# Four transformer blocks with mixed attention branches, feed-forward layers and final norm

A Trainium2 kernel in Tile, and a series of changes to it. Each change is traced through the code, then its result is given.

The kernel runs 512 tokens of width 1024 through four blocks, with the residual held in four SBUF tiles `k.x[t]`. Weights arrive as blocks of up to 1024 columns through `Stream`: `load` brings one into a `wr` slot, `prep` splits it into a high and a low F32R part in `wh` and `wl`, and `get` hands the parts to the matmuls. `pre_norm` squares, scales and transposes each token tile into `k.hh` and `k.hl`, and projections add three F32R products per weight tile in PSUM banks tagged `b0` to `b7`. Attention jobs compute scores, softmax weights, transposed weights and value products, with `Blocks` handing out 42 small and 3 large SBUF tags. Tracked reads, writes and slot releases order the engines, and `in_order` adds explicit edges in the opening of `even` and around a few sync-queue loads.

## The inputs

The reference program's inputs, by name, type and shape:

~~~text
x: float32 [1, 512, 1024]
rel_bias: float32 [32, 20]
even_norm1: float32 [1, 1024]
even_w_in: float32 [1, 1024, 3072]
diff_lambda: float32 [1, 4, 64]
diff_subln: float32 [1, 128]
even_w_out: float32 [1, 1024, 1024]
odd_norm1: float32 [1, 1024]
odd_w_in: float32 [1, 1024, 1984]
mla_q_norm: float32 [1, 256]
mla_w_uq: float32 [1, 256, 768]
mla_kv_norm: float32 [1, 128]
mla_w_ukv: float32 [1, 128, 1024]
odd_w_out: float32 [1, 1024, 1024]
ffn_norm: float32 [2, 1024]
ffn_w_in: float32 [2, 1024, 5632]
ffn_conv_w: float32 [2, 3, 2816]
ffn_conv_b: float32 [2, 2816]
ffn_w_out: float32 [2, 2816, 1024]
final_norm: float32 [1024]
norm_mix_pre_2: float32 [2, 1024]
norm_mix_post_2: float32 [2, 1024]
norm_ffn_pre_2: float32 [2, 1024]
norm_ffn_post_2: float32 [2, 1024]
w_in_2: float32 [2, 1024, 5888]
b_gate_2: float32 [2, 3072]
qk_norm_q_2: float32 [2, 64]
qk_norm_k_2: float32 [2, 64]
w_pool_2: float32 [2, 4, 128, 128]
pool_scale_2: float32 [2, 512]
rpb_2: float32 [2, 8, 15, 31]
w_branch_2: float32 [2, 3, 512, 1024]
w_out_2: float32 [2, 1024, 1024]
w_up_2: float32 [2, 1024, 5632]
conv_w_2: float32 [2, 3, 5632]
conv_b_2: float32 [2, 5632]
w_down_2: float32 [2, 2816, 1024]
~~~

## The kernel

This version passes the check below. Parts that the changes do not touch are left out, as marked.

~~~python
import math
from collections import deque
from contextlib import ExitStack, contextmanager
import numpy as np
import concourse.bass as bass
from concourse import mybir
F32 = mybir.dt.float32
F32R = mybir.dt.float32r
AF = mybir.ActivationFunctionType
ALU = mybir.AluOpType
PSUM = bass.MemoryType.PSUM
DRAM = bass.MemoryType.DRAM
P, S, D, NT, KT = 128, 512, 1024, 4, 8
FF, FM = 2816, 22
NEG = -1e30
EPS = 1e-6
CH = 1024
RAW, HB = 3, 4
NBLK = 42
NB8 = 3
MERGE1 = [("g", 0), ("u", 0), ("g", 1), ("u", 1), ("g", 2), ("u", 2), ("u", 3), ("g", 3), ("w", 0), ("g", 4),
          ("z", 0), ("z", 2), ("g", 5), ("z", 4), ("g", 6), ("g", 7), ("z", 6)]
ORDER = mybir.DependencyInfo(mybir.DependencyClass.NoSync, mybir.DependencyReason.DATA)
PE, ACT, DVE, SP = (getattr(mybir.EngineType, n) for n in ("PE", "Activation", "DVE", "SP"))
def _kt(w, k0, nk, c0, nc):
    return w[k0 * P:(k0 + nk) * P, c0:c0 + nc].reshape(nk, P, nc).transpose(1, 0, 2).reshape(P, nk * nc)
def weight_plan(I):
    out = []
    def add(key, a, scale=1.0):
        out.append((key, scale, a))
    def tcols(key, w, c0, scale=1.0):
        add(key, _kt(w, 0, w.shape[0] // P, c0, P), scale)
    def rows(key, w):
        for kt in range(w.shape[0] // P):
            add((key, kt), _kt(w, kt, 1, 0, D))
    def ffn(l, wi, wo, first, second):
        for m in range(FM):
            tcols((l, "up0", m), wi, first + m * P)
            tcols((l, "up1", m), wi, second + m * P)
        rows((l, "down"), wo)
    w = I["even_w_in"][0]
    for c in range(4):
        add(("e", "va", c), _kt(w, 2 * c, 2, 1024, 512))
    for c in range(4):
        add(("e", "vd", c), _kt(w, 2 * c, 2, 2560, 512))
# ... lines 46 to 87 left out
    for l in range(2):
        w = I["w_in_2"][l]
        z = I["w_branch_2"][l]
        L = 2 + l
# ... lines 92 to 130 left out
COLS = {}
# ... lines 132 to 152 left out
def constants():
    C = {}
# ... lines 155 to 179 left out
    C["qrope"] = np.concatenate([np.tile(cos.T.astype(np.float32), (2, 1)) * sc,
                                 np.tile(sin.T.astype(np.float32), (2, 1)) * sc], axis=1).astype(np.float32)
# ... lines 182 to 206 left out
class Blocks:
# ... lines 208 to 210 left out
    def get(self, dt=F32, shape=None):
        tag = self.free.popleft()
        self.n += 1
        name = f"{self.prefix}_{self.n}"
        t = self.pool.tile(shape or self.shape, dt, name=name, tag=tag, bufs=1)
        self.tag[id(t)] = (tag, t)
        return t
    def put(self, *tiles):
        for t in tiles:
            tag, _ = self.tag.pop(id(t))
            self.free.append(tag)
class Stream:
    def __init__(self, k, w, plan):
        self.k, self.w, self.plan = k, w, plan
        self.loaded = self.prepped = self.lo = self.hi = 0
        self.raw, self.parts = {}, {}
    def load(self):
        i = self.loaded
        raw = self.k.sb.tile([P, CH], F32, name=f"wr{i}", tag="wr", bufs=RAW)
        n = self.plan[i][2]
        self.k.nc.sync.dma_start(raw[:, :n], self.w[i, :, :n])
        self.raw[i] = raw
        self.loaded += 1
    def prep(self):
        i = self.prepped
        nc = self.k.nc
        key, scale, n = self.plan[i]
        while self.loaded <= i:
            self.load()
        raw = self.raw.pop(i)
        hi = self.k.sb.tile([P, CH], F32R, name=f"wh{i}", tag="wh", bufs=HB)
        lo = self.k.sb.tile([P, CH], F32R, name=f"wl{i}", tag="wl", bufs=HB)
        if scale == 1.0:
            nc.scalar.copy(hi[:, :n], raw[:, :n])
            nc.vector.tensor_sub(lo[:, :n], raw[:, :n], hi[:, :n].bitcast(F32))
        else:
            nc.scalar.activation(hi[:, :n], raw[:, :n], AF.Copy, scale=scale)
            nc.vector.scalar_tensor_tensor(lo[:, :n], raw[:, :n], scale, hi[:, :n].bitcast(F32),
                                           op0=ALU.mult, op1=ALU.subtract)
        self.parts[i] = (hi, lo)
        self.prepped += 1
        while self.loaded < min(self.prepped + RAW, len(self.plan)):
            self.load()
    def get(self, *keys, ahead=HB):
        for i in range(self.lo, self.hi):
            self.parts.pop(i)
        self.lo, self.hi = self.hi, self.hi + len(keys)
        for j, key in enumerate(keys):
            assert self.plan[self.lo + j][0] == key, (self.plan[self.lo + j][0], key)
        while self.prepped < min(self.lo + ahead, len(self.plan)):
            self.prep()
        return [self.parts[i] for i in range(self.lo, self.hi)]
NEED = object()
class Kernel:
    def __init__(self, tc, a, plan, sb, ps, dram):
        self.tc, self.nc, self.a, self.sb, self.ps, self.dram = tc, tc.nc, a, sb, ps, dram
        self.ws = Stream(self, a["w"], plan)
        self.blk = Blocks(sb, "k", NBLK, [P, S])
        self.b8 = Blocks(sb, "e", NB8, [P, 2048])
        self.uid = 0
        self.flip = 0
    def bank(self, i):
        self.uid += 1
        return self.ps.tile([P, S], F32, name=f"b{i}_{self.uid}", tag=f"b{i}", bufs=1)
    def dbank(self):
        self.dturn = (getattr(self, "dturn", -1) + 1) % 3
        return self.bank((0, 1, 7)[self.dturn])
    def small(self, w=1):
        self.uid += 1
        return self.sb.tile([P, 16], F32, name=f"s{self.uid}", tag="sm", bufs=40)[:, :w]
    def const(self, name, shape, dt=F32):
        return self.sb.tile(shape, dt, name=name, tag=name, bufs=1)
    def row(self, src, off, n):
        return bass.AP(tensor=src.tensor, offset=src.offset + off, ap=[[0, P], [1, n]])
    @contextmanager
    def in_order(self, *engines):
        cur = self.nc.cur_bb
        before = {id(i) for i in cur.bb.instructions}
        yield
        assert self.nc.cur_bb is cur
        last = {}
        for i in cur.bb.instructions:
            if i.engine not in engines:
                continue
            if id(i) not in before and i.engine in last:
                self.tc.add_manual_dep(i, last[i.engine].name, ORDER, reason="in_order")
            last[i.engine] = i
    def mm3(self, out, sh, sl, mh, ml, start, stop):
        mm = self.nc.tensor.matmul
        mm(out, sl, mh, start=start, stop=False)
        mm(out, sh, ml, start=False, stop=False)
        mm(out, sh, mh, start=False, stop=stop)
    def products(self, out, pairs):
        for i, (s, m) in enumerate(pairs):
            self.nc.tensor.matmul(out, s, m, start=i == 0, stop=i == len(pairs) - 1)
    def stack(self, qh, ql, kh=None, kl=None):
        h, g = slice(0, 64), slice(64, P)
        dma = lambda o, i: self.nc.sync.dma_start(o.bitcast(F32), i.bitcast(F32))
        qb = self.blk.get(F32R)
        keys = []
        for part in (kh, kl):
            if part is not None:
                kb = self.blk.get(F32R)
                dma(kb[h], part[g])
                dma(kb[g], part[g])
                dma(part[g], part[h])
                keys.append((part, kb))
        dma(qb[g], qh[g])
        dma(qb[h], ql[g])
        dma(qh[g], ql[h])
        self.blk.put(ql)
        return [qh, qb] + [z for pair in keys for z in pair]
    def stacked(self, store, hd, c, w):
        q, kh, kl = store[hd], store[2 + hd], store[4 + hd]
        return [(q[:, c], kl[:, w]), (q[:, c], kh[:, w])]
    def split(self, hi, lo, src):
        self.nc.scalar.copy(hi, src)
        self.nc.vector.tensor_sub(lo, src, hi.bitcast(F32))
    def evac(self, out, src):
        self.flip ^= 1
        if self.flip:
            self.nc.vector.tensor_copy(out, src)
        else:
            self.nc.scalar.copy(out, src)
    def rstd(self, ss, inv):
# ... lines 336 to 339 left out
        return r
    def pre_norm(self, gsrc, goff, queue=None):
        nc = self.nc
        e = self.b8.get()
        grow = e[:, :D]
        (queue or nc.sync).dma_start(grow, self.row(gsrc, goff, D))
        hb = self.b8.get()
        hs = [hb[:, :D], hb[:, D:]]
        ss = {}
        def sumsq(t):
            s = self.small()
            nc.scalar.activation(e[:, D:], self.x[t], AF.Square, accum_out=s)
            ss[t] = s
        def scale(t):
            r = self.rstd(ss.pop(t), 1.0 / D)
            nc.vector.scalar_tensor_tensor(hs[t % 2], self.x[t], r, grow, op0=ALU.mult, op1=ALU.mult)
        def turn(t):
            for half in range(2):
                b = self.bank(2 * t + half)
                for j in range(4):
                    c = (4 * half + j) * P
                    nc.tensor.transpose(b[:, j * P:(j + 1) * P], hs[t % 2][:, c:c + P], self.ident)
                src = b.rearrange("p (k q) -> p k q", k=4)
                dst = (slice(None), slice(4 * half, 4 * half + 4), slice(t * P, (t + 1) * P))
                self.split(self.hh[dst], self.hl[dst], src)
        def end():
            self.b8.put(e, hb)
        def first(t):
            sumsq(t)
        def second(t):
            scale(t)
        self.junk = e[:, D:]
        return [first, second, turn], end
    def staged(self, stages, fill=None, pre=None):
        n, done = len(stages), 0
        for s in range(NT + n - 1):
            if pre and s < NT:
                pre(s)
            for k in range(n - 1, -1, -1):
                if 0 <= s - k < NT:
                    stages[k](s - k)
            if fill and s >= NT - 1:
                while done < min(s - n + 1, NT):
                    fill(done)
                    done += 1
        while fill and done < NT:
            fill(done)
            done += 1
    def t_tile(self, out, part, nk, c0, hh, hl, start=True, stop=True, cols=slice(0, S), width=P):
        wh, wl = part
        for j in range(nk):
            c = c0 + j * width
            self.mm3(out[:, cols], wh[:, c:c + P], wl[:, c:c + P], hh(j)[:, cols], hl(j)[:, cols],
                     start and j == 0, stop and j == nk - 1)
    def r_tile(self, out, part, t, kts, n, c0=0, start=True, stop=True, hh=None, hl=None):
        wh, wl = part
        for i, kt in enumerate(kts):
            sh = hh(kt) if hh else self.hh[:, kt]
            sl = hl(kt) if hl else self.hl[:, kt]
            sh, sl = sh[:, t * P:(t + 1) * P], sl[:, t * P:(t + 1) * P]
            c = c0 + i * n
            self.mm3(out[:, :n], sh, sl, wh[:, c:c + n], wl[:, c:c + n],
                     start and i == 0, stop and i == len(kts) - 1)
    def h_hi(self, j):
        return self.hh[:, j]
    def h_lo(self, j):
        return self.hl[:, j]
    def row_proj(self, keys, lh, ll, hold, stages, fill, ahead=None):
        n = len(keys)
        banks = [self.bank(i) for i in range(8)]
# ... lines 410 to 420 left out
        def some(t, i0, i1):
            for halves in (((0, 1),) if fill else ((0,), (1,))):
                for i in range(i0, i1):
                    kt = n - hold + i
                    one(t, kt, parts[i], kt == 0, kt == n - 1, halves)
        def first(t):
            some(t, 1, hold)
            if ahead and t == NT - 1:
# ... lines 429 to 436 left out
    def weave(self, dense, attn, gap):
# ... lines 438 to 440 left out
        while d_live or a_live:
# ... lines 442 to 468 left out
            stuck = 0 if moved else stuck + 1
            assert stuck < 3, "dense work and attention wait for each other"
    def attention(self, jobs):
        seq = [(j, u) for j in jobs for u in range(len(j.units))]
# ... lines 473 to 494 left out
class Job:
    PAIR = [[(0, 3, 0, 512)], [(0, 0, 0, 128), (0, 2, 128, 384)], [(0, 1, 0, 256)], [(1, 1, 0, 256)],
            [(1, 0, 0, 128), (1, 2, 128, 384)], [(1, 3, 0, 512)]]
    ONE = [[(0, 3, 0, 512)], [(0, 0, 0, 128), (0, 2, 128, 384)], [(0, 1, 0, 256)]]
    def __init__(self, k, units, qk, table, out, ready, begin, tail):
        self.k, self.units, self.qk, self.table, self.out = k, units, qk, table, out
        self.ready, self._begin, self._tail = ready, begin, tail
        self.st = {}
        self.pt = {}
    def begin(self):
        self._begin(self)
    def tail(self):
# ... lines 507 to 528 left out
    def weights(self, u):
# ... lines 530 to 534 left out
        for i, (hd, t, off, w) in enumerate(self.units[u]):
            nc.vector.tensor_scalar(s[:, off:off + w], s[:, off:off + w], r[:, i:i + 1], None, op0=ALU.mult)
    def turn(self, u):
        k, nc = self.k, self.k.nc
        s, _ = self.st.pop(u)
        k.tflip = 1 - getattr(k, "tflip", 0)
        b = k.bank(4 + k.tflip)
        for hd, t, off, w in self.units[u]:
            if hd not in self.pt:
                self.pt[hd] = k.b8.get()
            for j in range(w // P):
                c = off + j * P
                nc.tensor.transpose(b[:, c:c + P], s[:, c:c + P], k.ident)
        for hd, t, off, w in self.units[u]:
            pt = self.pt[hd].rearrange("p (j q) -> p j q", j=4)
            k.evac(pt[:, 0:w // P, t * P:(t + 1) * P], b[:, off:off + w].rearrange("p (j q) -> p j q", q=P))
        k.blk.put(s)
class DiffJob(Job):
# ... lines 553 to 579 left out
    def weights(self, u):
# ... lines 581 to 594 left out
        k.blk.put(s1)
    def turn(self, u):
        k, nc = self.k, self.k.nc
        ts = self.units[u]
        s = self.st.pop(u)[0][0]
        k.tflip = 1 - getattr(k, "tflip", 0)
        b = k.bank(4 + k.tflip)
        if 0 not in self.pt:
            self.pt[0] = k.b8.get()
        pt = self.pt[0].rearrange("p (j q) -> p j q", j=4)
        w = sum((t + 1) * P for t in ts)
        for c in range(0, w, P):
            nc.tensor.transpose(b[:, c:c + P], s[:, c:c + P], k.ident)
        off = 0
        for t in ts:
            n = (t + 1) * P
            k.evac(pt[:, 0:t + 1, t * P:(t + 1) * P], b[:, off:off + n].rearrange("p (j q) -> p j q", q=P))
            off += n
        k.blk.put(s)
# ... lines 614 to 617 left out
class Block1:
    def __init__(self, k):
        self.k = k
    def tables(self):
        k, nc, a = self.k, self.k.nc, self.k.a
        self.brev = k.dram.tile([20, 640], F32, name="brev")
        b = k.b8.get()
        rel, oh, mk = b[:32, 0:20], b[:32, 32:672], b[:20, 704:1344]
        o = b[:20, 1376:2016]
        nc.gpsimd.dma_start(rel, a["rel_bias"])
        nc.gpsimd.dma_start(oh, a["onehot"])
        nc.gpsimd.dma_start(mk, a["relmask"])
        for i, (c, n) in enumerate(((0, 512), (512, 128))):
            bk = k.bank(6 + i)
            nc.tensor.matmul(bk[:20, :n], rel, oh[:, c:c + n], start=True, stop=True)
            nc.vector.tensor_add(o[:, c:c + n], bk[:20, :n], mk[:, c:c + n])
        nc.sync.dma_start(self.brev, o)
        k.b8.put(b)
    def table(self, h):
        t = self.k.blk.get()
        src = self.brev
        self.k.nc.sync.dma_start(t, bass.AP(tensor=src.tensor, offset=src.offset + h * 640, ap=[[1, P], [1, S]]))
        return t
    def qk_proj(self, key, p, store, flip=True):
        k, nc = self.k, self.k.nc
        got = []
        for i, nm in enumerate("qk"):
            part, = k.ws.get((key, nm, p))
            b = k.dbank()
            for j in range(KT):
                k.t_tile(b, (part[0][:, j * P:], part[1][:, j * P:]), 1, 0, lambda _: k.hh[:, j], lambda _: k.hl[:, j],
                         j == 0, j == KT - 1)
                yield 650
            hi, lo = k.blk.get(F32R), k.blk.get(F32R)
            if nm == "q" and flip:
                nc.scalar.copy(rev(hi), tiles(b))
                nc.vector.tensor_sub(rev(lo), tiles(b), rev(hi).bitcast(F32))
            else:
                k.split(hi, lo, b)
            got += [hi, lo]
        store[p] = k.stack(*got)
    def heads64(self, store, p):
        def qk(hd, t, n):
            return self.k.stacked(store[p], hd, slice(t * P, (t + 1) * P), slice(0, n))
        return qk
    def pair_tail(self, V, col, store, p, tabs, out, kt, unflip=True):
        k, nc = self.k, self.k.nc
        def tail(job):
            def values():
                b = k.bank(6)
                for j in range(NT):
                    for hd in (1, 0):
                        pt = tiles4(job.pt[hd])
                        nc.tensor.matmul(b[64 * hd:64 * hd + 64, j * P:], V[j][:, col(hd):col(hd) + 64],
                                         pt[:, j, j * P:], start=j == 0, stop=j == NT - 1)
                hi, lo = k.blk.get(F32R), k.blk.get(F32R)
                nc.scalar.copy(rev(hi), tiles(b))
                nc.vector.tensor_sub(rev(lo), tiles(b), rev(hi).bitcast(F32))
                out[kt] = (hi, lo)
                k.b8.put(job.pt[0], job.pt[1])
            return [values]
        return tail
    def start(self):
        self.first = self.k.pre_norm(self.k.a["even_norm1"], 0)
    def even(self):
        k, nc, a = self.k, self.k.nc, self.k.a
        (square, scale, turn), end = self.first
        Va, Vd = {}, {}
        parts, vb = [], {}
        def fill(t, c):
            if c == 0:
                vb[t] = k.bank(2 * t)
            k.r_tile(vb[t], parts[c], t, (2 * c, 2 * c + 1), S, start=c == 0, stop=c == 3)
        def begin():
            vb[0] = k.bank(0)
            wh, wl = parts[0]
            h, g = [k.hh[:, j, :P] for j in range(2)], [k.hl[:, j, :P] for j in range(2)]
            w, v = [wh[:, :S], wh[:, S:]], [wl[:, :S], wl[:, S:]]
            pairs = list(zip(h, w)) + list(zip(h, v)) + list(zip(g, w))
            for i, (st, mv) in enumerate(pairs):
                nc.tensor.matmul(vb[0], st, mv, start=i == 0, stop=False)
        with k.in_order(PE, ACT, DVE):
            square(0)
            scale(0)
            k.ws.prep()
            square(1)
            turn(0)
            k.ws.prep()
            parts.extend(k.ws.get(*[("e", "va", c) for c in range(2)], ahead=2))
            scale(1)
            begin()
            square(2)
            turn(1)
            fill(0, 1)
            scale(2)
            fill(1, 0)
            fill(1, 1)
            square(3)
            turn(2)
            scale(3)
            k.ws.prep()
            fill(2, 0)
            fill(2, 1)
            turn(3)
            k.ws.prep()
            nc.scalar.copy(k.identr, k.ident)
            fill(3, 0)
            fill(3, 1)
        end()
        self.vrest("e", "va", 2, vb, Va)
        vb = {t: k.bank(2 * t + 1) for t in range(NT)}
        self.vrest("e", "vd", 0, vb, Vd)
        with k.in_order(SP):
            self.lam()
            nc.sync.dma_start(k.cols, a["cols"])
        self.tables()
        at, n = COLS[2, "bg"]
        nc.vector.tensor_scalar(k.cols[:, at:at + 2 * n], k.cols[:, at:at + 2 * n], 0.5, None, op0=ALU.mult)
        store, out, tabs = {}, {}, {}
        def begin(p):
            def f(job):
                if p < 4:
                    tabs[p] = [self.table(2 * p), self.table(2 * p + 1)]
                else:
                    tabs[p] = [self.table(4 + p)] * 2
            return f
        def free_qk(p, tail):
            def f(job):
                fns = tail(job)
                first = fns[0]
                def g():
                    k.blk.put(*store.pop(p))
                    k.blk.put(tabs[p][0])
                    if p < 4:
                        k.blk.put(tabs[p][1])
                    first()
                    if p == 3:
                        k.blk.put(*Va.values())
# ... lines 756 to 760 left out
        for p in range(4):
            jobs.append(Job(k, Job.PAIR, self.heads64(store, p), tab(p), out, lambda p=p: p in store, begin(p),
                            free_qk(p, self.pair_tail(Va, lambda hd, p=p: (2 * p + hd) * 64, store, p, tabs, out, p))))
        for h in range(4):
            p = 4 + h
            jobs.append(DiffJob(k, self.heads64(store, p), tab(p), out, lambda p=p: p in store, begin(p),
                                free_qk(p, self.diff_tail(Vd, h, out, p))))
        def dense():
# ... lines 769 to 777 left out
        return self.out_rest("e", out, 0)
    def vrest(self, key, nm, c0, vb, V):
        k = self.k
        for c in range(c0, 4):
            part, = k.ws.get((key, nm, c))
            for t in range(NT):
                k.r_tile(vb[t], part, t, (2 * c, 2 * c + 1), S, start=c == 0, stop=c == 3)
        for t in range(NT):
            V[t] = k.blk.get()
            k.evac(V[t], vb[t])
    def lam(self):
        k, nc, a = self.k, self.k.nc, self.k.a
        b = k.blk.get()
        nc.sync.dma_start(b[:, :256], k.row(a["diff_lambda"], 0, 256))
        v = b[:, :256].rearrange("p (a b d) -> p a b d", a=2, b=2)
        pr = b[:, 256:384].rearrange("p (a d) -> p a d", a=2)
        s, e = k.small(2), k.small(2)
        nc.vector.tensor_mul(pr, v[:, :, 0], v[:, :, 1])
        nc.vector.tensor_reduce(s, pr, axis=mybir.AxisListType.X, op=ALU.add)
        nc.scalar.activation(e, s, AF.Exp)
        nc.vector.tensor_sub(k.neglam, e[:, 1:2], e[:, 0:1])
        nc.vector.tensor_scalar_add(k.neglam, k.neglam, -0.2)
        nc.sync.dma_start(k.subln, k.row(a["diff_subln"], 0, P))
        nc.vector.tensor_scalar(k.subln, k.subln, 0.8, None, op0=ALU.mult)
        k.blk.put(b)
    def diff_tail(self, V, h, out, kt):
        k, nc = self.k, self.k.nc
        st = {}
        def tail(job):
# ... lines 807 to 820 left out
            def norm():
                r = k.rstd(st["ss"], 1.0 / P)
                b, o = st["b"], st["o"]
                for t in range(NT):
                    c = slice(t * P, (t + 1) * P)
                    nc.vector.scalar_tensor_tensor(o[:, c], b[:, c], r[:, t:t + 1], k.subln, op0=ALU.mult, op1=ALU.mult)
            def turn():
                k.tflip = 1 - getattr(k, "tflip", 0)
                b, o = k.bank(4 + k.tflip), st["o"]
                for t in range(NT):
                    nc.tensor.transpose(b[:, t * P:(t + 1) * P], o[:, t * P:(t + 1) * P], k.ident)
                hi, lo = k.blk.get(F32R), k.blk.get(F32R)
                nc.scalar.copy(rev(hi), tiles(b))
                nc.vector.tensor_sub(rev(lo), tiles(b), rev(hi).bitcast(F32))
                out[kt] = (hi, lo)
                k.blk.put(o)
# ... lines 837 to 866 left out
    def odd(self, ff):
# ... lines 868 to 873 left out
        parts = []
        def ahead():
            parts.extend(k.ws.get(*[("o", "dn", c) for c in range(2)]))
        def fill(t):
            if not parts:
                ahead()
            db[t] = k.bank(2 * t)
            for c in range(2):
                k.r_tile(db[t], parts[c], t, (2 * c, 2 * c + 1), 448, start=c == 0, stop=c == 3)
# ... lines 883 to 921 left out
        store, out, tabs, mla = {}, {}, {}, {}
        def begin(p):
            def f(job):
                tabs[p] = [self.table(12 + 2 * p), self.table(13 + 2 * p)]
            return f
# ... lines 927 to 954 left out
                def values():
                    k.blk.put(*mla.pop(h))
                    b = k.bank(6)
                    pt = tiles4(job.pt[0])
                    for j in range(NT):
                        nc.tensor.matmul(b[:, j * P:], Vm[j][:, h * P:(h + 1) * P], pt[:, j, j * P:],
                                         start=j == 0, stop=j == NT - 1)
                    hi, lo = k.blk.get(F32R), k.blk.get(F32R)
                    k.split(hi, lo, b)
                    out[4 + h] = (hi, lo)
                    k.b8.put(job.pt[0])
# ... lines 966 to 1028 left out
def tiles4(t):
    return t.rearrange("p (j q) -> p j q", j=4)
class FFN:
    def __init__(self, k, l):
        self.k, self.l = k, l
        self.parts = None
        self.act = {}
    def ahead(self):
        l = self.l
        self.parts = self.k.ws.get(*[(l, f"up{i}", m) for m in range(2) for i in range(2)])
    def fill(self, t):
        if t % 2 == 0:
            return
        k, l = self.k, self.l
        if self.parts is None:
            self.ahead()
        if t == 1:
            self.b0 = [k.bank(i) for i in range(4)]
        c = slice((t - 1) * P, (t + 1) * P)
        for i in range(4):
            k.t_tile(self.b0[i], self.parts[i], KT, 0, k.h_hi, k.h_lo, cols=c)
    def col(self, key, m):
        at, _ = COLS[(self.l,) + key]
        return self.k.cols[:, at + m:at + m + 1]
    def up(self):
# ... lines 1054 to 1094 left out
        k.b8.put(*tmp)
    def down(self, stages, fill, ahead=None, hold=4):
        k = self.k
        k.row_proj([((self.l, "down"), kt) for kt in range(FM)], lambda i: self.act[i][0], lambda i: self.act[i][1],
# ... lines 1099 to 1102 left out
class Block2:
    def __init__(self, k):
        self.k = k
    def post(self, gpost, goff):
        k, nc = self.k, self.k.nc
        grow = self.halves(gpost, goff)
        st = {}
        def first(t, b):
            s = k.small(2)
            for h in range(2):
# ... lines 1113 to 1130 left out
    def final_norm(self):
        k, nc = self.k, self.k.nc
        grow = self.halves(k.a["final_norm"], 0)
        st = {}
        def first(t, b):
            k.residual(t, b)
            s = st[t] = k.small()
# ... lines 1138 to 1144 left out
    def mix(self, l, ff):
        k, nc, a = self.k, self.k.nc, self.k.a
        L = 2 + l
# ... lines 1148 to 1153 left out
        qb, kvb, parts = {}, {}, []
        def ahead():
            parts.extend(k.ws.get(*[(L, "aq", c) for c in range(2)]))
        def fill(t):
            if not parts:
                ahead()
            qb[t] = k.bank(2 * t)
            for c in range(2):
                k.r_tile(qb[t], parts[c], t, (2 * c, 2 * c + 1), S, start=c == 0, stop=c == 3)
# ... lines 1163 to 1182 left out
        Q = [k.blk.get(F32R) for _ in range(8)]
        K = [(k.blk.get(F32R), k.blk.get(F32R)) for _ in range(2)]
# ... lines 1185 to 1188 left out
        NA = {}
# ... lines 1190 to 1233 left out
        return f2
    def end(self, ff):
        k, nc = self.k, self.k.nc
        e = k.b8.get()
        k.junk = e[:, :D]
        first, second, end0 = self.post(k.a["norm_ffn_post_2"], D)
        out = k.a["out"][0].rearrange("(t p) d -> t p d", p=P)
        def both(t):
            second(t)
            for h, queue in enumerate((nc.sync, nc.scalar)):
                c = slice(h * S, h * S + S)
                queue.dma_start(out[t][:, c], k.x[t][:, c])
        ff.down([first, both], None)
        end0()
    def axial_qkv(self, l, qb, kvb, Q, K, V):
        k, nc, a = self.k, self.k.nc, self.k.a
        X = mybir.AxisListType.X
# ... lines 1251 to 1266 left out
        st = {}
        def prep(t):
            c = slice(t * P, (t + 1) * P)
            kq = k.blk.get()
            nc.scalar.copy(V[:, c], kvb[t][:, P:])
            for src, n, tb in ((kvb[t][:, :P], 2, tk), (qb[t], 8, tq)):
                if n == 2:
                    u, v = kq[:, :P], kq[:, P:256]
                else:
                    u, v = k.blk.get(), k.blk.get()
                uv, vv, sv = (z.rearrange("p (n d) -> p n d", d=64) for z in (u, v, src))
                sm = k.small(n)
                nc.scalar.activation(u, src, AF.Square)
                nc.vector.tensor_reduce(sm, uv, axis=X, op=ALU.add)
                r = k.rstd(sm, 1.0 / 64).unsqueeze(2).to_broadcast([P, n, 64])
                s4 = sv.rearrange("p n (x h f) -> p n x h f", x=2, h=2)
                v4 = vv.rearrange("p n (x h f) -> p n x h f", x=2, h=2)
                sn = tb[:, 256:].rearrange("p (t x h f) -> p t x h f", t=4, x=2, h=2)[:, t]
                for h in range(2):
                    nc.vector.tensor_mul(v4[:, :, :, h], s4[:, :, :, 1 - h],
                                         sn[:, :, h][:, None].to_broadcast([P, n, 2, 16]))
                nc.vector.tensor_mul(uv, sv, tb[:, t * 64:(t + 1) * 64][:, None].to_broadcast([P, n, 64]))
                nc.vector.tensor_add(u, u, v)
                if n == 2:
                    kd = kq[:, 256:].rearrange("p (h s d) -> p h s d", s=2, d=64)
                    for i in range(2):
                        nc.vector.tensor_mul(kd[:, :, i], uv, r)
                else:
                    nc.vector.tensor_mul(uv, uv, r)
                    k.blk.put(v, qb[t])
                    qs = [k.blk.get(F32R), k.blk.get(F32R)]
                    for half in range(2):
                        qv = qs[half].rearrange("p (h s d) -> p h s d", s=2, d=64)
                        uh = uv[:, 4 * half:4 * half + 4]
                        nc.scalar.copy(qv[:, :, 0], uh)
                        nc.vector.tensor_sub(qv[:, :, 1], uh, qv[:, :, 0].bitcast(F32))
                    k.blk.put(u)
            st[t] = (kq, qs)
            if t % 2:
                k.blk.put(self.kvt[t // 2])
        def turn(t):
            c = slice(t * P, (t + 1) * P)
            kq, qs = st.pop(t)
            b = k.bank(6)
            for j in range(2):
                nc.tensor.transpose(b[:, j * P:(j + 1) * P], kq[:, 256 + j * P:256 + (j + 1) * P], k.ident)
            for j in range(2):
                k.split(K[j][0][:, c], K[j][1][:, c], b[:, j * P:(j + 1) * P])
            for half in range(2):
                b = k.bank(4 + half)
                for j in range(4):
                    nc.tensor.transpose(b[:, j * P:(j + 1) * P].bitcast(F32R), qs[half][:, j * P:(j + 1) * P], k.identr)
                for j in range(4):
                    k.evac(Q[4 * half + j][:, c], b[:, j * P:(j + 1) * P])
            k.blk.put(kq, *qs)
        for t in range(NT + 1):
            if t < NT:
                prep(t)
                yield 1
            if t > 0:
                turn(t - 1)
                yield 1
        k.blk.put(tq, tk)
    def axial_job(self, p, Q, K, V, ya):
        k, nc = self.k, self.k.nc
        def tail(job):
            def values():
                b = k.bank(6)
                kv = p // 2
                for j in range(NT):
                    for hd in (1, 0):
                        nc.tensor.matmul(b[64 * hd:64 * hd + 64, :], V[:, j * P + kv * 64:j * P + kv * 64 + 64],
                                         tiles4(job.pt[hd])[:, j], start=j == 0, stop=j == NT - 1)
                k.blk.put(Q[2 * p], Q[2 * p + 1])
                hi, lo = k.blk.get(F32R), k.blk.get(F32R)
                k.split(hi, lo, b)
                ya[p] = (hi, lo)
                k.b8.put(job.pt[0], job.pt[1])
                if p == 3:
                    k.blk.put(*K[0], *K[1], V)
            return [values]
        job = AxialJob(k, [[(hd, t, 0, 512)] for hd in range(2) for t in range(NT)], None, lambda hd, t, n: None, ya,
                       lambda: len(k.blk.free) >= 2, lambda job: None, tail)
        job.ops = (p, Q, K)
        return job
    def merge_pool(self, l, macc):
        k, nc = self.k, self.k.nc
        d, yb = {}, {}
        ed = k.blk.get()
        nc.sync.dma_start(ed[:, :64], k.a["pedge"])
        for op, i in MERGE1:
            while len(k.blk.free) < 4:
                yield NEED
            if op == "u":
                yield from self.pool(l, i, ed, d)
            elif op == "w":
                yield from self.pool_mix(l, d, yb)
                k.blk.put(ed)
            elif op == "g":
                yield from self.gate(2 + l, 1, i)
            else:
                yield from self.pair(2 + l, 1, i, yb, macc)
        for v in yb.values():
            k.blk.put(*v)
# ... lines 1371 to 1479 left out
    def na_values(self, l, NA, Vn):
        k, nc = self.k, self.k.nc
        L = 2 + l
# ... lines 1483 to 1530 left out
    def na_job(self, l, p, NA, store, Vn, yc):
        k, nc, a = self.k, self.k.nc, self.k.a
        tb = {}
        W = [(0, 192), (64, 320), (192, 448), (320, 512)]
        def begin(job):
            raw, inner, edge = k.blk.get(), k.blk.get(), [k.blk.get(), k.blk.get()]
            src = a["rpb"]
            for hd in range(2):
                off = src.offset + (l * 8 + 2 * p + hd) * 16 * 480
                nc.sync.dma_start(raw[:, 256 * hd:256 * hd + 256],
                                  bass.AP(tensor=src.tensor, offset=off, ap=[[480, 16], [32, 8], [1, 256]]))
            m0, m1 = NA["mask"]
            for hd in range(2):
                v = raw[:, 256 * hd:256 * hd + 256].rearrange("p (r j) -> p j r", r=8)
                def put(dst, c0, n, m):
                    r = lambda z: z.rearrange("p (j r) -> p j r", r=8)
                    nc.vector.tensor_add(r(dst), v[:, c0:c0 + n], r(m))
                put(inner[:, 256 * hd:256 * hd + 256], 0, 32, m0[:, :256])
                put(edge[hd][:, :192], 8, 24, m0[:, 256:448])
                put(edge[hd][:, 192:256], 0, 8, m0[:, 448:512])
                put(edge[hd][:, 256:384], 8, 16, m1[:, :P])
            k.blk.put(raw)
            tb["t"] = (inner, edge)
        def table(hd, t, n):
            inner, edge = tb["t"]
            if t in (1, 2):
                return inner[:, 256 * hd:256 * hd + 256]
            return edge[hd][:, 0:192] if t == 0 else edge[hd][:, 192:384]
        def qk(hd, t, n):
            return k.stacked(store[p], hd, slice(t * P, (t + 1) * P), slice(*W[t]))
        def tail(job):
            def values():
                inner, edge = tb["t"]
                k.blk.put(*store.pop(p), inner, *edge)
                b = k.bank(6)
                for t in (3, 0, 1, 2):
                    for i in range(2):
                        for hd in (1, 0):
                            nc.tensor.matmul(b[64 * hd:64 * hd + 64, t * P:(t + 1) * P],
                                             Vn[t + i][:, p * P + 64 * hd:p * P + 64 * hd + 64],
                                             job.pt[0][:, hd * 1024 + (2 * t + i) * P:hd * 1024 + (2 * t + i + 1) * P],
                                             start=i == 0, stop=i == 1)
                hi, lo = k.blk.get(F32R), k.blk.get(F32R)
                src = b.rearrange("p (t i r) -> p t i r", t=4, i=16)[:, :, ::-1, ::-1]
                ph, pl = (z.rearrange("p (r t i) -> p t i r", r=8, t=4) for z in (hi, lo))
                nc.scalar.copy(ph, src)
                nc.vector.tensor_sub(pl, src, ph.bitcast(F32))
                yc[p] = (hi, lo)
                k.b8.put(job.pt[0])
            return [values]
        return NaJob(k, [[(hd, 1, 0, 256), (hd, 2, 256, 256)] if u == 0 else [(hd, 0, 0, 192), (hd, 3, 192, 192)]
                         for hd in range(2) for u in range(2)], qk, table, yc,
                     lambda: p in store and len(k.blk.free) >= (2 if tb else 6), begin, tail)
class AxialJob(Job):
    def scores(self, u):
        k, nc = self.k, self.k.nc
        k.sflip = 1 - getattr(k, "sflip", 0)
        b = k.bank(2 + k.sflip)
        s = k.blk.get()
        mx, sm = k.small(2), k.small(2)
        hd, t, _, _ = self.units[u][0]
        p, Q, K = self.ops
        q = Q[2 * p + hd][:, t * P:(t + 1) * P]
        kh, kl = K[p // 2]
        nc.tensor.matmul(b, q, kl, start=True, stop=False)
        nc.tensor.matmul(b, q, kh, start=False, stop=True)
        nc.vector.tensor_reduce(mx[:, :1], b, axis=mybir.AxisListType.X, op=ALU.max, negate=True)
        nc.scalar.activation(s, b, AF.Exp, bias=mx[:, :1], accum_out=sm[:, :1])
        self.st[u] = (s, sm)
class NaJob(Job):
    def turn(self, u):
        k, nc = self.k, self.k.nc
        s, _ = self.st.pop(u)
        k.tflip = 1 - getattr(k, "tflip", 0)
        b = k.bank(4 + k.tflip)
        if 0 not in self.pt:
            self.pt[0] = k.b8.get()
        n = 0
        for hd, t, off, w in self.units[u]:
            for j in range(2):
                c = off + (64 * j if w == 192 else P * j)
                nc.tensor.transpose(b[:, n * P:(n + 1) * P], s[:, c:c + P], k.ident)
                n += 1
        n = 0
        for hd, t, off, w in self.units[u]:
            o = hd * 1024 + 2 * t * P
            k.evac(self.pt[0][:, o:o + 256], b[:, n * P:(n + 2) * P])
            n += 2
        k.blk.put(s)
def build(tc, a, plan):
    nc = tc.nc
    with ExitStack() as ctx:
        sb = ctx.enter_context(tc.tile_pool(name="sb", bufs=1))
        ps = ctx.enter_context(tc.tile_pool(name="ps", bufs=1, space=PSUM))
        dram = ctx.enter_context(tc.tile_pool(name="dram", bufs=1, space=DRAM))
        k = Kernel(tc, a, plan, sb, ps, dram)
        k.x = [k.const(f"x{t}", [P, D]) for t in range(NT)]
        xin = a["x"][0].rearrange("(t p) d -> t p d", p=P)
        k.ident = k.const("ident_sb", [P, P])
        k.cols = k.const("cols_sb", [P, a["cols"].shape[1]])
        k.identr = k.const("identr_sb", [P, P], F32R)
        b1 = Block1(k)
        k.mhalf = k.const("mhalf", [P, 16])
        nc.gpsimd.memset(k.mhalf, -0.5)
        nc.scalar.dma_start(k.ident, a["ident"])
        nc.scalar.activation(k.small(16), k.mhalf, AF.Square)
        with k.in_order(SP):
            nc.sync.dma_start(k.x[0], xin[0])
            b1.start()
            for t in range(1, NT):
                if t < 3:
                    k.ws.load()
                nc.sync.dma_start(k.x[t], xin[t])
            k.ws.load()
        k.neglam = k.const("neglam", [P, 1])
        k.subln = k.const("subln_sb", [P, P])
        k.hh = k.const("hh", [P, KT, S], F32R)
        k.hl = k.const("hl", [P, KT, S], F32R)
        z, b = k.hl[:, 0, :P].bitcast(F32), k.bank(7)
        nc.vector.memset(z, 0.0)
        for _ in range(32):
            nc.tensor.matmul(b[:, :P], z, z, start=True, stop=True)
        ff = b1.even()
        ff = b1.odd(ff)
        b2 = Block2(k)
        ff = b2.mix(0, ff)
        ff = b2.mix(1, ff)
        b2.end(ff)
def host(inputs):
    I = {n: np.asarray(v) for n, v in inputs.items()}
    arrays, plan = {}, weight_plan(I)
    w = np.zeros((len(plan), P, CH), np.float32)
    for i, (key, scale, m) in enumerate(plan):
        w[i, :, :m.shape[1]] = m
    arrays["w"] = w
    arrays["cols"] = column_vectors(I)
    arrays["rpb"] = rpb_layout(I["rpb_2"])
    for n in ROWS:
        arrays[n] = np.ascontiguousarray(I[n])
    arrays.update(constants())
    return arrays, [(key, scale, m.shape[1]) for key, scale, m in plan]
ROWS = ["x", "rel_bias", "even_norm1", "diff_lambda", "diff_subln", "odd_norm1", "mla_q_norm", "mla_kv_norm",
        "ffn_norm", "final_norm", "norm_mix_pre_2", "norm_mix_post_2", "norm_ffn_pre_2", "norm_ffn_post_2",
        "qk_norm_q_2", "qk_norm_k_2"]
def kernel(**inputs):
    import concourse.bacc as bacc
    import concourse.tile as tile
    from concourse.bass_utils import run_bass_kernel_spmd
    given, plan = host(inputs)
    nc = bacc.Bacc("TRN2", target_bir_lowering=False, num_devices=1)
    arrays, aps = {}, {}
    for name, arr in given.items():
        arrays[f"in_{name}_dram"] = arr
        aps[name] = nc.dram_tensor(f"in_{name}_dram", arr.shape, mybir.dt.from_np(arr.dtype), kind="ExternalInput").ap()
    aps["out"] = nc.dram_tensor("out_0_dram", (1, S, D), F32, kind="ExternalOutput").ap()
# ... lines 1686 to 1690 left out
~~~

## The check

Each version is built for the chip and then run in the instruction-level simulator with its race detector on. The run must end, and the outputs must be finite and agree with the reference within bounds. A version can fail by a data race (a PSUM bank conflict among them), a semaphore race, a deadlock, NaN or inf, wrong values, a read of memory that it has not written, or a refusal by the build. The simulator fills memory that was never written with NaN and refuses most reads of bytes that still belong to an earlier tile. Tile gives a tile its slot at its first write; tiles of one tag take their slots in the order in which the code first writes them, while other ready work may be reordered; a deadlock over slots is found when the kernel is built.

## Change 1, to the kernel above

~~~diff
--- before.py
+++ after.py
@@ -1,6 +1,6 @@
 import math
 from collections import deque
-from contextlib import ExitStack, contextmanager
+from contextlib import ExitStack
 import numpy as np
 import concourse.bass as bass
 from concourse import mybir
@@ -251,13 +251,13 @@
         self.prepped += 1
         while self.loaded < min(self.prepped + RAW, len(self.plan)):
             self.load()
-    def get(self, *keys, ahead=HB):
+    def get(self, *keys):
         for i in range(self.lo, self.hi):
             self.parts.pop(i)
         self.lo, self.hi = self.hi, self.hi + len(keys)
         for j, key in enumerate(keys):
             assert self.plan[self.lo + j][0] == key, (self.plan[self.lo + j][0], key)
-        while self.prepped < min(self.lo + ahead, len(self.plan)):
+        while self.prepped < min(self.lo + HB, len(self.plan)):
             self.prep()
         return [self.parts[i] for i in range(self.lo, self.hi)]
 NEED = object()
@@ -282,19 +282,6 @@
         return self.sb.tile(shape, dt, name=name, tag=name, bufs=1)
     def row(self, src, off, n):
         return bass.AP(tensor=src.tensor, offset=src.offset + off, ap=[[0, P], [1, n]])
-    @contextmanager
-    def in_order(self, *engines):
-        cur = self.nc.cur_bb
-        before = {id(i) for i in cur.bb.instructions}
-        yield
-        assert self.nc.cur_bb is cur
-        last = {}
-        for i in cur.bb.instructions:
-            if i.engine not in engines:
-                continue
-            if id(i) not in before and i.engine in last:
-                self.tc.add_manual_dep(i, last[i.engine].name, ORDER, reason="in_order")
-            last[i.engine] = i
     def mm3(self, out, sh, sl, mh, ml, start, stop):
         mm = self.nc.tensor.matmul
         mm(out, sl, mh, start=start, stop=False)
@@ -678,59 +665,26 @@
             return [values]
         return tail
     def start(self):
-        self.first = self.k.pre_norm(self.k.a["even_norm1"], 0)
+        self.first = self.k.pre_norm(self.k.a["even_norm1"], 0, self.k.nc.scalar)
     def even(self):
         k, nc, a = self.k, self.k.nc, self.k.a
-        (square, scale, turn), end = self.first
+        stages, end = self.first
         Va, Vd = {}, {}
         parts, vb = [], {}
-        def fill(t, c):
-            if c == 0:
-                vb[t] = k.bank(2 * t)
-            k.r_tile(vb[t], parts[c], t, (2 * c, 2 * c + 1), S, start=c == 0, stop=c == 3)
-        def begin():
-            vb[0] = k.bank(0)
-            wh, wl = parts[0]
-            h, g = [k.hh[:, j, :P] for j in range(2)], [k.hl[:, j, :P] for j in range(2)]
-            w, v = [wh[:, :S], wh[:, S:]], [wl[:, :S], wl[:, S:]]
-            pairs = list(zip(h, w)) + list(zip(h, v)) + list(zip(g, w))
-            for i, (st, mv) in enumerate(pairs):
-                nc.tensor.matmul(vb[0], st, mv, start=i == 0, stop=False)
-        with k.in_order(PE, ACT, DVE):
-            square(0)
-            scale(0)
-            k.ws.prep()
-            square(1)
-            turn(0)
-            k.ws.prep()
-            parts.extend(k.ws.get(*[("e", "va", c) for c in range(2)], ahead=2))
-            scale(1)
-            begin()
-            square(2)
-            turn(1)
-            fill(0, 1)
-            scale(2)
-            fill(1, 0)
-            fill(1, 1)
-            square(3)
-            turn(2)
-            scale(3)
-            k.ws.prep()
-            fill(2, 0)
-            fill(2, 1)
-            turn(3)
-            k.ws.prep()
-            nc.scalar.copy(k.identr, k.ident)
-            fill(3, 0)
-            fill(3, 1)
+        def fill(t):
+            if not parts:
+                parts.extend(k.ws.get(*[("e", "va", c) for c in range(2)]))
+            vb[t] = k.bank(2 * t)
+            for c in range(2):
+                k.r_tile(vb[t], parts[c], t, (2 * c, 2 * c + 1), S, start=c == 0, stop=c == 3)
+        k.staged(stages, fill)
         end()
         self.vrest("e", "va", 2, vb, Va)
         vb = {t: k.bank(2 * t + 1) for t in range(NT)}
         self.vrest("e", "vd", 0, vb, Vd)
-        with k.in_order(SP):
-            self.lam()
-            nc.sync.dma_start(k.cols, a["cols"])
+        self.lam()
         self.tables()
+        nc.sync.dma_start(k.cols, a["cols"])
         at, n = COLS[2, "bg"]
         nc.vector.tensor_scalar(k.cols[:, at:at + 2 * n], k.cols[:, at:at + 2 * n], 0.5, None, op0=ALU.mult)
         store, out, tabs = {}, {}, {}
@@ -1315,7 +1269,7 @@
             for half in range(2):
                 b = k.bank(4 + half)
                 for j in range(4):
-                    nc.tensor.transpose(b[:, j * P:(j + 1) * P].bitcast(F32R), qs[half][:, j * P:(j + 1) * P], k.identr)
+                    nc.tensor.transpose(b[:, j * P:(j + 1) * P], qs[half][:, j * P:(j + 1) * P].bitcast(F32), k.ident)
                 for j in range(4):
                     k.evac(Q[4 * half + j][:, c], b[:, j * P:(j + 1) * P])
             k.blk.put(kq, *qs)
@@ -1628,28 +1582,21 @@
         xin = a["x"][0].rearrange("(t p) d -> t p d", p=P)
         k.ident = k.const("ident_sb", [P, P])
         k.cols = k.const("cols_sb", [P, a["cols"].shape[1]])
-        k.identr = k.const("identr_sb", [P, P], F32R)
         b1 = Block1(k)
+        nc.sync.dma_start(k.x[0], xin[0])
+        b1.start()
+        nc.scalar.dma_start(k.ident, a["ident"])
+        nc.sync.dma_start(k.x[1], xin[1])
+        k.ws.load()
+        k.ws.load()
+        for t in range(2, NT):
+            nc.sync.dma_start(k.x[t], xin[t])
         k.mhalf = k.const("mhalf", [P, 16])
         nc.gpsimd.memset(k.mhalf, -0.5)
-        nc.scalar.dma_start(k.ident, a["ident"])
-        nc.scalar.activation(k.small(16), k.mhalf, AF.Square)
-        with k.in_order(SP):
-            nc.sync.dma_start(k.x[0], xin[0])
-            b1.start()
-            for t in range(1, NT):
-                if t < 3:
-                    k.ws.load()
-                nc.sync.dma_start(k.x[t], xin[t])
-            k.ws.load()
         k.neglam = k.const("neglam", [P, 1])
         k.subln = k.const("subln_sb", [P, P])
         k.hh = k.const("hh", [P, KT, S], F32R)
         k.hl = k.const("hl", [P, KT, S], F32R)
-        z, b = k.hl[:, 0, :P].bitcast(F32), k.bank(7)
-        nc.vector.memset(z, 0.0)
-        for _ in range(32):
-            nc.tensor.matmul(b[:, :P], z, z, start=True, stop=True)
         ff = b1.even()
         ff = b1.odd(ff)
         b2 = Block2(k)
~~~

The change removes `in_order`, the `ahead` argument, the warm-up matmuls and `k.identr`, runs the first norm of `even` through `k.staged`, and reorders the opening loads. Two things are to be checked: whether every `wr`, `wh` and `wl` tile gets its slot without a circular wait once `fill` calls `k.ws.get`, and whether the `k.ident` transposes in `axial_qkv` give `Q` the same values.

`build` calls `k.ws.load()` twice, and `k.staged(stages, fill)` reaches `fill(0)` after `turn(1)`. There `k.ws.get` has `self.lo` 0 and prepares blocks 0 to 3, which fill the `HB` = 4 slots of `wh` and of `wl` without a wait. After block i is prepared, the furthest load is block i + 3; it takes the `wr` slot of block i, whose copy and subtraction come earlier in the code. The next `get`, in `vrest`, prepares blocks 4 and 5 over blocks 0 and 1. Their last readers are in `fill(3)`, traced earlier, and so is `turn(3)`, which `fill(3)` needs. No manual edge puts a `turn(3)` copy behind a waiting one. Every wait points backwards, so no circle forms.

The `qs` tiles are F32R, so both halves of `qv` are rounded when written. The transposes now read those bytes as fp32 against `k.ident`; the Trainium skill, page "PSUM — Partial Sum Buffer", says that a transpose writes its input dtype uncast. `k.evac` stores already rounded numbers into F32R `Q`, which leaves them unchanged.

Verdict: it passes the check.

Result: the version passed the check.

## Change 2, on top of change 1

~~~diff
--- before.py
+++ after.py
@@ -20,8 +20,6 @@
 NB8 = 3
 MERGE1 = [("g", 0), ("u", 0), ("g", 1), ("u", 1), ("g", 2), ("u", 2), ("u", 3), ("g", 3), ("w", 0), ("g", 4),
           ("z", 0), ("z", 2), ("g", 5), ("z", 4), ("g", 6), ("g", 7), ("z", 6)]
-ORDER = mybir.DependencyInfo(mybir.DependencyClass.NoSync, mybir.DependencyReason.DATA)
-PE, ACT, DVE, SP = (getattr(mybir.EngineType, n) for n in ("PE", "Activation", "DVE", "SP"))
 def _kt(w, k0, nk, c0, nc):
     return w[k0 * P:(k0 + nk) * P, c0:c0 + nc].reshape(nk, P, nc).transpose(1, 0, 2).reshape(P, nk * nc)
 def weight_plan(I):
@@ -1288,7 +1286,7 @@
                 b = k.bank(6)
                 kv = p // 2
                 for j in range(NT):
-                    for hd in (1, 0):
+                    for hd in range(2):
                         nc.tensor.matmul(b[64 * hd:64 * hd + 64, :], V[:, j * P + kv * 64:j * P + kv * 64 + 64],
                                          tiles4(job.pt[hd])[:, j], start=j == 0, stop=j == NT - 1)
                 k.blk.put(Q[2 * p], Q[2 * p + 1])
@@ -1517,9 +1515,9 @@
                 inner, edge = tb["t"]
                 k.blk.put(*store.pop(p), inner, *edge)
                 b = k.bank(6)
-                for t in (3, 0, 1, 2):
+                for t in range(NT):
                     for i in range(2):
-                        for hd in (1, 0):
+                        for hd in range(2):
                             nc.tensor.matmul(b[64 * hd:64 * hd + 64, t * P:(t + 1) * P],
                                              Vn[t + i][:, p * P + 64 * hd:p * P + 64 * hd + 64],
                                              job.pt[0][:, hd * 1024 + (2 * t + i) * P:hd * 1024 + (2 * t + i + 1) * P],
~~~

The change deletes the module constants `ORDER`, `PE`, `ACT`, `DVE` and `SP`, and makes the value matmuls of `axial_job` and `na_job` take heads and tiles in ascending order. Two things are to be checked: whether each `start=True` matmul into `b` leaves the written-bits of every unfinished group intact, and whether no remaining code reads a deleted name.

In `axial_job` every matmul covers all 512 fp32 columns of `b`, one bank. Head 0 writes partitions 0 to 63 and head 1 writes 64 to 127, each with one `start` at `j == 0`. The Trainium skill, page "PSUM — Partial Sum Buffer", states that a starting matmul clears bits over the whole bank, but only in the 32-partition quadrants it writes. Head 0 clears quadrants 0 and 1, head 1 clears 2 and 3, so neither touches the other's group in either order.

In `na_job` a group is one head and one `t`: two matmuls on the same 128 columns. Between them stands only the other head's matmul, in other quadrants. Tile `t + 1` starts after both heads have passed `i == 1`, so its clear meets only finished groups, whose data stay and whose columns no later matmul writes. Same-bank writes to one tile keep code order.

`ORDER` and the engine names served `in_order` and its `with` lines, which the version it starts from no longer has. The printed code selects engines through `nc.tensor`, `nc.scalar` and the like, and `P` is assigned separately. No printed line reads a deleted name.

Verdict: it passes the check.

Result: the version passed the check.

## Change 3, to the kernel above

~~~diff
--- before.py
+++ after.py
@@ -727,10 +727,9 @@
         self.vrest("e", "va", 2, vb, Va)
         vb = {t: k.bank(2 * t + 1) for t in range(NT)}
         self.vrest("e", "vd", 0, vb, Vd)
-        with k.in_order(SP):
-            self.lam()
-            nc.sync.dma_start(k.cols, a["cols"])
+        self.lam()
         self.tables()
+        nc.sync.dma_start(k.cols, a["cols"])
         at, n = COLS[2, "bg"]
         nc.vector.tensor_scalar(k.cols[:, at:at + 2 * n], k.cols[:, at:at + 2 * n], 0.5, None, op0=ALU.mult)
         store, out, tabs = {}, {}, {}
~~~

The change takes `self.lam()` out of `k.in_order(SP)` and issues the `k.cols` load after `self.tables()` instead of before it. Two things are to be checked: whether the sync-queue DMAs of `lam` and `tables` can be scheduled among the weight loads without a circular wait over slots, and whether every reader of `k.cols` comes after its load.

`lam` issues two sync-queue DMAs, into `b` and into `k.subln`. `b` is one of `NBLK` = 42 blocks while `Va` and `Vd` hold eight, and `k.subln` has a tag of its own. `tables` takes one of `NB8` = 3 large tiles after `end()` has returned two. Its `brev` store waits for `o`, hence for banks 6 and 7, which the two `vrest` calls release once weight blocks 0 to 7 are consumed.

In the other direction, a `wr` slot waits for the copy and subtraction of the block three earlier, and a `wh` or `wl` slot for the matmuls of the block four earlier, in `begin`, `fill` and `vrest`. None of those reads `b`, `k.subln`, `brev` or `k.cols`. The dependency runs one way, and removing the SP edges adds none, so no circle exists.

The `k.cols` load moves across the body of `tables` only. That body touches `rel`, `oh`, `mk`, `o`, `bk` and `self.brev`. The in-place `nc.vector.tensor_scalar` on `k.cols` still follows the load, and `FFN.col` reads later still, so the tracked read-after-write orders them.

Verdict: it passes the check.

Result: the version passed the check.

## Change 4, on top of change 2

~~~diff
--- before.py
+++ after.py
@@ -651,7 +651,7 @@
             def values():
                 b = k.bank(6)
                 for j in range(NT):
-                    for hd in (1, 0):
+                    for hd in range(2):
                         pt = tiles4(job.pt[hd])
                         nc.tensor.matmul(b[64 * hd:64 * hd + 64, j * P:], V[j][:, col(hd):col(hd) + 64],
                                          pt[:, j, j * P:], start=j == 0, stop=j == NT - 1)
~~~

The change makes the value matmuls in `pair_tail` take head 0 before head 1 within each `j`. Two things are to be checked: whether the `start` matmul of one head leaves the written-bits of the other head's half of `b` intact, and whether `job.pt[0]` and `job.pt[1]` are fully written where read and held until their last matmul.

`b` is one bank of 512 fp32 columns. Head 0 writes its partitions 0 to 63 and head 1 its partitions 64 to 127, in eight matmuls. The Trainium skill, page "PSUM — Partial Sum Buffer", limits the clear of a starting matmul to the quadrants it writes: 0 and 1 for head 0, 2 and 3 for head 1. At `j == 0` each head writes all 512 columns and sets their bits. The matmuls for `j` = 1, 2, 3 write columns from 128, 256 and 384 on, subsets whose bits are all set, so each accumulates throughout. The other head's start, before or after, leaves those bits alone.

`Job.PAIR` gives each head widths 128, 256, 384 and 512 for `t` = 0 to 3, so `turn` writes `pt[:, j]` at column tile `t` for every `j <= t`. The read `pt[:, j, j * P:]` covers exactly the tiles with `t >= j`, all written. `k.b8.put(job.pt[0], job.pt[1])` stands after the loop, and a successor's first write waits for the four matmuls that read the tile whose tag it takes.

Verdict: it passes the check.

Result: the version passed the check.

## Change 5, to the kernel above

~~~diff
--- before.py
+++ after.py
@@ -257,7 +257,7 @@
         self.lo, self.hi = self.hi, self.hi + len(keys)
         for j, key in enumerate(keys):
             assert self.plan[self.lo + j][0] == key, (self.plan[self.lo + j][0], key)
-        while self.prepped < min(self.lo + ahead, len(self.plan)):
+        while self.prepped < min(self.lo + HB, len(self.plan)):
             self.prep()
         return [self.parts[i] for i in range(self.lo, self.hi)]
 NEED = object()
~~~

The change makes `Stream.get` always prepare weights up to `HB` blocks past `self.lo`, so its `ahead` argument no longer has an effect. Two things are to be checked: whether each `wh` and `wl` tile written by `k.ws.prep()` inside `k.in_order(PE, ACT, DVE)` gets a slot whose earlier readers can finish first, and whether the `wr` loads keep free slots throughout `even`.

Inside `k.in_order(PE, ACT, DVE)` each engine's instructions are chained in code order. Two `k.ws.prep()` calls prepare blocks 0 and 1; then `k.ws.get(..., ahead=2)` with `self.lo` 0 runs its loop to `HB` = 4 and prepares blocks 2 and 3. All four `wh` slots are taken. The `k.ws.prep()` before `fill(2, 0)` is therefore block 4, and its `nc.scalar.copy(hi[:, :n], raw[:, :n])` needs one of them released.

Blocks 0 and 1 are read through `fill(3, 0)` and `fill(3, 1)`, and blocks 2 and 3 in `vrest`, also for `t` = 3. The `t` = 3 matmuls all need token tile 3 of `k.hh`, which `turn(3)` writes by the `nc.scalar.copy` in `split`. The ACT chain places that copy behind block 4's copy. Block 4's copy waits for a slot, the slot for `t` = 3 matmuls, those for `turn(3)`, and `turn(3)` for block 4's copy: the circle closes.

For `wr`, `RAW` = 3 slots hold blocks 4, 5 and 6. Block 7's load needs block 4's slot, which the blocked copy still has to read. The schedule cannot advance.

Verdict: it deadlocks.

Result: the version deadlocked.

~~~text
DeadlockException: Deadlock detected!
Tile wr7_250 (needed by I-251, InstDMACopy from kernel.py::231) is waiting for a slot of tag 'wr' of pool 'sb' (bufs=3); all of that tag's slots are held by wr4_159, wr5_165, wr6_171.
Tile wh4_246 (needed by I-248, InstTensorCopy from kernel.py::244) is waiting for a slot of tag 'wh' of pool 'sb' (bufs=4); all of that tag's slots are held by wh0_133, wh1_155, wh2_161, wh3_167.
If the tiles on a line above must be live at the same time, raise bufs= for their tag or give some of them another tag.
  line 1686, in kernel: with tile.TileContext(nc) as tc:
~~~
